# A change to a kernel

A Trainium2 kernel in Tile. Each change is traced through the code before it is run; then its result is given, and at the end why.

## The inputs

From the reference program:

~~~python
D_MODEL = 1024
BATCH = 1
SEQ = 1024
DEPTH = 1
N_MIXERS = 2
N_ATTN_LAYERS = (DEPTH + N_MIXERS - 1) // N_MIXERS
N_FOURIER_LAYERS = DEPTH // N_MIXERS
N_DIFF_HEADS = 8
DIFF_HEAD_DIM = D_MODEL // N_DIFF_HEADS // 2
DIFF_V_DIM = 2 * DIFF_HEAD_DIM
Q_BLOCK = 128
N_FOURIER_GROUPS = 4
FOURIER_GROUP_DIM = D_MODEL // N_FOURIER_GROUPS
N_EXPERT_GROUPS = 4
EXPERTS_PER_GROUP = 4
N_EXPERTS = N_EXPERT_GROUPS * EXPERTS_PER_GROUP
EXPERT_TOP_K = 2
D_EXPERT = D_MODEL // 2
N_ADA = 6
ADA_INIT_SCALE = 0.5
EPS = 1e-6
kernel_name = "hybrid_diffattn_fnet_hmoe_adaln"
_drawn_inputs = setup_inputs
def setup_inputs(seed: int = 0) -> dict:
    key = jax.random.key(seed)
    ks = jax.random.split(key, 24)
    D = D_MODEL
    def nrm(k, shape, scale):
        return jax.random.normal(k, shape, jnp.float32) * scale
    return {
        "x": nrm(ks[0], (BATCH, SEQ, D), 1.0),
        "c": nrm(ks[1], (BATCH, D), 1.0),
        "ada_w": nrm(ks[2], (DEPTH, D, N_ADA * D), ADA_INIT_SCALE * D ** -0.5),
        "ada_b": nrm(ks[3], (DEPTH, N_ADA * D), 0.02),
        "norm_mix": 1.0 + nrm(ks[4], (DEPTH, D), 0.02),
        "norm_ffn": 1.0 + nrm(ks[5], (DEPTH, D), 0.02),
        "attn_w_in": nrm(ks[6], (N_ATTN_LAYERS, D, 3 * D), D ** -0.5),
        "attn_lam_q1": nrm(ks[7], (N_ATTN_LAYERS, DIFF_HEAD_DIM), 0.1),
        "attn_lam_k1": nrm(ks[8], (N_ATTN_LAYERS, DIFF_HEAD_DIM), 0.1),
        "attn_lam_q2": nrm(ks[9], (N_ATTN_LAYERS, DIFF_HEAD_DIM), 0.1),
        "attn_lam_k2": nrm(ks[10], (N_ATTN_LAYERS, DIFF_HEAD_DIM), 0.1),
        "attn_subln": 1.0 + nrm(ks[11], (N_ATTN_LAYERS, DIFF_V_DIM), 0.02),
        "attn_w_out": nrm(ks[12], (N_ATTN_LAYERS, N_DIFF_HEADS * DIFF_V_DIM, D), (N_DIFF_HEADS * DIFF_V_DIM) ** -0.5),
        "fourier_w_in": nrm(ks[13], (N_FOURIER_LAYERS, D, D), D ** -0.5),
        "fourier_w_out": nrm(ks[14], (N_FOURIER_LAYERS, D, D), D ** -0.5),
        "router_group_w": nrm(ks[15], (DEPTH, D, N_EXPERT_GROUPS), D ** -0.5),
        "router_group_b": nrm(ks[16], (DEPTH, N_EXPERT_GROUPS), 0.01),
        "router_expert_w": nrm(ks[17], (DEPTH, D, N_EXPERT_GROUPS, EXPERTS_PER_GROUP), D ** -0.5),
        "router_expert_b": nrm(ks[18], (DEPTH, N_EXPERT_GROUPS, EXPERTS_PER_GROUP), 0.01),
        "expert_w_gate": nrm(ks[19], (DEPTH, N_EXPERTS, D, D_EXPERT), D ** -0.5),
        "expert_w_up": nrm(ks[20], (DEPTH, N_EXPERTS, D, D_EXPERT), D ** -0.5),
        "expert_w_down": nrm(ks[21], (DEPTH, N_EXPERTS, D_EXPERT, D), D_EXPERT ** -0.5),
        "norm_final": 1.0 + nrm(ks[22], (D,), 0.02),
    }
def setup_inputs(seed=0):
    import zlib
    import numpy as np
    out = dict(_drawn_inputs(seed))
    spreads = {}
    factors = {'norm_mix': 8.0,
     'norm_ffn': 5.288,
     'attn_lam_q1': 41.56,
     'attn_lam_k1': 60.744,
     'attn_lam_q2': 8.0,
     'attn_lam_k2': 8.0,
     'attn_subln': 7.882,
     'router_group_b': 8.0,
     'router_expert_b': 8.0,
     'norm_final': 8.038}
    for name, (base, spread) in spreads.items():
        noise = np.random.default_rng([zlib.crc32(name.encode()), seed]).standard_normal(out[name].shape)
        drawn = base * np.exp(spread * noise) if base else spread * noise
        out[name] = __import__('jax').numpy.asarray(drawn.astype(out[name].dtype))
    for name, factor in factors.items():
        out[name] = (out[name] * factor).astype(out[name].dtype)
    return out
~~~

## The kernel

This version passes the check below. Parts that the changes do not touch are left out, as marked.

~~~python
import concourse.bass as bass
import concourse.tile as tile
from concourse import mybir
F32 = mybir.dt.float32
F32R = mybir.dt.float32r
BF = mybir.dt.bfloat16
F16 = mybir.dt.float16
I32 = mybir.dt.int32
AF = mybir.ActivationFunctionType
OP = mybir.AluOpType
AX = mybir.AxisListType
PSUM = bass.MemoryType.PSUM
DRAM = bass.MemoryType.DRAM
P = 128
S = 1024
D = 1024
KT = D // P
TB = S // P
H = 8
DH = 64
G = 4
E = 4
NE = G * E
F = 512
EPS = 1e-6
LAM_INIT = 0.2
PAD_ROWS = P
def f(ap):
    return ap.bitcast(F32)
def build(tc, x, c, ada_w, ada_b, norm_mix, norm_ffn, w_in, lq1, lk1, lq2, lk2, subln, w_out,
          rgw, rgb, rew, reb, wg, wu, wd, norm_final, out, dbg=None):
    nc = tc.nc
    x = x.rearrange("b s d -> (b s) d")
    out = out.rearrange("b s d -> (b s) d")
    ada_w = ada_w[0]
    w_in = w_in[0].rearrange("(k p) n -> p k n", p=P)
    w_out = w_out[0].rearrange("(h p) n -> p h n", p=P)
    def bcast(row):
        return row.to_broadcast([P, row.shape[-1]])
    const = tc.alloc_tile_pool(name="const", bufs=1)
    dram = tc.alloc_tile_pool(name="dram", bufs=1, space=DRAM)
    od = dram.tile([H, P, S], F32, name="od")
# ... lines 43 to 48 stand in the diff
    onesm = const.tile([P, P], F32, name="onesm")
    epst = const.tile([P, 1], F32, name="epst")
    cols = const.tile([P, 40], F32, name="cols")
    scol = const.tile([P, KT], F32, name="scol")
    shcol = const.tile([P, KT], F32, name="shcol")
    gcol = const.tile([P, 1], F32, name="gcol")
    nlam = const.tile([P, 1], F32, name="nlam")
    L = const.tile([P, TB, 20], F32, name="L")
    hpool = tc.alloc_tile_pool(name="hT", bufs=1)
# ... lines 58 to 96 stand in the diff
    nc.scalar.activation(cond, cols[:, 0:8], AF.Exp, scale=-1.0)
    nc.vector.tensor_scalar(cond, cond, 1.0, None, op0=OP.add)
    nc.vector.reciprocal(cond, cond)
    condc = const.tile([P, KT], F32, name="condc")
    nc.vector.tensor_tensor(condc, cond, cols[:, 0:8], op=OP.mult)
    nc.vector.tensor_scalar(gcol, cols[:, 32:33], 1.0 - LAM_INIT, None, op0=OP.mult)
    lsum = st.tile([P, 2], F32, name="lsum")
    for i in range(2):
        lj = st.tile([P, DH], F32, name="lj")
        nc.vector.tensor_tensor(lj, lamv[:, 2 * i], lamv[:, 2 * i + 1], op=OP.mult)
        nc.vector.tensor_reduce(lsum[:, i:i + 1], lj, axis=AX.X, op=OP.add)
# ... lines 108 to 171 stand in the diff
        nc.scalar.activation(a[64:128, 1], pq[64:128], AF.Copy, scale=sc)
# ... lines 173 to 180 stand in the diff
        n = slice(ch * 512, (ch + 1) * 512)
        nc.scalar.copy(b[:, 0, n], pk)
        nc.vector.tensor_tensor(b[0:64, 1, n], pk[0:64], f(b[0:64, 0, n]), op=OP.subtract)
# ... lines 184 to 200 stand in the diff
        b = K[h]
# ... lines 202 to 218 stand in the diff
            r = at.tile([P, 1], F32, name="r", bufs=4)
            nc.vector.reciprocal(r, sm)
# ... lines 221 to 247 stand in the diff
            vk = slice((k % 4) * P, (k % 4) * P + P)
            nc.tensor.matmul(o, v[:, 0, vk], th[:, k], start=(k == 0), stop=False)
            nc.tensor.matmul(o, v[:, 0, vk], tl[:, k], start=False, stop=False)
# ... lines 251 to 256 stand in the diff
        nc.scalar.activation(sq, sq, AF.Exp, scale=-0.5)
# ... lines 258 to 264 stand in the diff
            a = at.tile([P, 512], F32, name="aw2", bufs=2)
            nc.sync.dma_start(a, ada_w[k * P:(k + 1) * P, c0:c0 + 512])
            if k == 0:
# ... lines 268 to 300 stand in the diff
    wpool.release()
    woH = hpool.tile([P, H, D], F32R, name="woH", tag="hH")
    woL = hpool.tile([P, H, D], F32R, name="woL", tag="hL")
    pp = tc.alloc_tile_pool(name="post", bufs=2)
    pps = tc.alloc_tile_pool(name="postp", bufs=2, space=PSUM)
    for h in range(H):
        wr = pp.tile([P, D], F32, name="wr", bufs=3)
        nc.sync.dma_start(wr, w_out[:, h])
        nc.scalar.copy(woH[:, h], wr)
        nc.vector.tensor_tensor(woL[:, h], wr, f(woH[:, h]), op=OP.subtract)
    g1b = pp.tile([P, D], F32, name="g1b", bufs=1)
    sh2b = pp.tile([P, D], F32, name="sh2b", bufs=1)
    s2b = pp.tile([P, D], F32, name="s2b", bufs=1)
    nfb = pp.tile([P, D], F32, name="nfb", bufs=1)
    nc.scalar.dma_start(g1b, bcast(modd[0:1]))
    nc.scalar.dma_start(sh2b, bcast(modd[1:2]))
    nc.scalar.dma_start(s2b, bcast(modd[2:3]))
    nc.scalar.dma_start(nfb, bcast(norm_ffn))
    nc.vector.scalar_tensor_tensor(s2b, s2b, 1.0, nfb, op0=OP.add, op1=OP.mult)
    wr20 = pp.tile([P, KT, 20], F32, name="wr20", bufs=1)
    nc.scalar.dma_start(wr20[:, :, 0:4], rgw[0].rearrange("(k p) g -> p k g", p=P))
    nc.scalar.dma_start(wr20[:, :, 4:20], rew[0].rearrange("(k p) g e -> p k (g e)", p=P))
    br20 = pp.tile([P, 20], F32, name="br20", bufs=1)
    nc.scalar.dma_start(br20[:, 0:4], bcast(rgb))
    nc.scalar.dma_start(br20[:, 4:20], bcast(reb.rearrange("b g e -> b (g e)")))
    zr = pp.tile([P, D], F32, name="zr", bufs=1)
    nc.gpsimd.memset(zr, 0.0)
    nc.scalar.dma_start(h2d[S:S + PAD_ROWS], zr)
    nc.scalar.dma_start(accd[S:S + PAD_ROWS], zr)
    for t in range(TB):
        tk = slice(t * P, (t + 1) * P)
        orw = pp.tile([P, H, P], F32, name="orw")
        nc.sync.dma_start(orw, od.rearrange("h p t -> p h t")[:, :, tk])
        xt = pp.tile([P, D], F32, name="xt")
        nc.sync.dma_start(xt, x[tk])
        oH = pp.tile([P, H, P], F32R, name="oH")
        oL = pp.tile([P, H, P], F32R, name="oL")
        nc.scalar.copy(oH, orw)
        nc.vector.tensor_tensor(oL, orw, f(oH), op=OP.subtract)
        py = pps.tile([P, D], F32, name="py")
        for h in range(H):
            for w, wt, s in ((oH, woH, 0), (oH, woL, 1), (oL, woH, 2)):
                for n in range(2):
                    nc.tensor.matmul(py[:, n * 512:(n + 1) * 512], w[:, h], wt[:, h, n * 512:(n + 1) * 512],
                                     start=(h == 0 and s == 0), stop=(h == H - 1 and s == 2))
        x1 = pp.tile([P, D], F32, name="x1")
        nc.vector.tensor_tensor(x1, py, g1b, op=OP.mult)
        nc.gpsimd.tensor_tensor(x1, x1, xt, op=OP.add)
        nc.sync.dma_start(accd[tk], x1)
        s2 = pp.tile([P, 1], F32, name="s2")
        h2 = pp.tile([P, D], F32, name="h2")
        nc.scalar.activation(h2, x1, AF.Square, accum_out=s2)
        nc.scalar.activation(s2, s2, AF.Ln, scale=1.0 / D, bias=epst)
        nc.scalar.activation(s2, s2, AF.Exp, scale=-0.5)
        nc.vector.scalar_tensor_tensor(h2, x1, s2, s2b, op0=OP.mult, op1=OP.mult)
        nc.gpsimd.tensor_tensor(h2, h2, sh2b, op=OP.add)
        nc.sync.dma_start(h2d[tk], h2)
        h2T = pp.tile([P, KT, P], F32, name="h2T")
        for kk in range(2):
            pt = pps.tile([P, 4, P], F32, name="pt")
            for i in range(4):
                k = kk * 4 + i
                nc.tensor.transpose(pt[:, i], h2[:, k * P:(k + 1) * P], ident)
            nc.scalar.copy(h2T[:, kk * 4:kk * 4 + 4], pt)
        pl = pps.tile([P, 20], F32, name="pl")
        for k in range(KT):
            nc.tensor.matmul(pl, h2T[:, k], wr20[:, k], start=(k == 0), stop=(k == KT - 1))
        nc.vector.tensor_tensor(L[:, t], pl, br20, op=OP.add)
    pps.release()
    pp.release()
    hpool.release()
    mp = tc.alloc_tile_pool(name="moe", bufs=1)
    mps = tc.alloc_tile_pool(name="moep", bufs=1, space=PSUM)
    rt = tc.alloc_tile_pool(name="route", bufs=1)
    WP = {}
    def load_piece(e, i):
        raw = mp.tile([P, 2048], F32, name="wraw", bufs=3)
        if i < 4:
            src = (wg if i % 2 == 0 else wu)[0, e].rearrange("(k p) n -> p k n", p=P)
            hf = i // 2
            nc.sync.dma_start(raw.rearrange("p (k n) -> p k n", k=KT), src[:, :, hf * 256:hf * 256 + 256])
        else:
            src = wd[0, e].rearrange("(t p) n -> p t n", p=P)
            j = (i - 4) * 2
            nc.sync.dma_start(raw.rearrange("p (t n) -> p t n", t=2), src[:, j:j + 2])
        pw = mp.tile([P, 2, 2048], F32R, name="pw", bufs=NPIECE)
        nc.scalar.copy(pw[:, 0], raw)
        nc.vector.tensor_tensor(pw[:, 1], raw, f(pw[:, 0]), op=OP.subtract)
# ... lines 389 to 401 left out
    nc.gpsimd.iota(pj, pattern=[[0, 1]], base=S, channel_multiplier=1, allow_small_or_imprecise_dtypes=True)
    njn = mp.tile([P, 1], F32, name="njn")
    nc.gpsimd.iota(njn, pattern=[[0, 1]], base=0, channel_multiplier=-1, allow_small_or_imprecise_dtypes=True)
    g2b = mp.tile([P, D], F32, name="g2b")
# ... lines 406 to 410 left out
    def onehot_max(name, src, mx):
        v.tensor_reduce(mx, src, axis=AX.X, op=OP.max)
        o = rtile(name, TB, 4)
        wm = rtile(name + "w", TB)
        v.tensor_tensor(o, src, mx[:, :, None].to_broadcast([P, TB, 4]), op=OP.is_equal)
        v.tensor_tensor(o, o, prib, op=OP.mult)
# ... lines 417 to 424 left out
    v.tensor_tensor(ge, gl, gmax[:, :, None].to_broadcast([P, TB, 4]), op=OP.subtract)
    nc.scalar.activation(ge, ge, AF.Exp)
    gw = rtile("gw", TB)
    v.tensor_reduce(gw, ge, axis=AX.X, op=OP.add)
# ... lines 429 to 431 left out
    v.tensor_tensor(t16, el, oGb, op=OP.mult)
    es = rtile("es", TB, E)
    v.tensor_reduce(es, t16.rearrange("p t g e -> p t e g"), axis=AX.X, op=OP.add)
    m1 = rtile("m1", TB)
    o1 = onehot_max("o1", es, m1)
    lim = rtile("lim", TB, E)
    v.tensor_scalar(lim, o1, 0.5, -3.0e38, op0=OP.subtract, op1=OP.mult)
    v.tensor_tensor(es, es, lim, op=OP.min)
    m2 = rtile("m2", TB)
    o2 = onehot_max("o2", es, m2)
    d2 = rtile("d2", TB)
    v.tensor_tensor(d2, m2, m1, op=OP.subtract)
    nc.scalar.activation(d2, d2, AF.Exp)
    w1 = rtile("w1", TB)
    v.tensor_scalar(w1, d2, 1.0, None, op0=OP.add)
    v.reciprocal(w1, w1)
    v.tensor_tensor(w1, w1, gw, op=OP.mult)
    v.tensor_tensor(d2, d2, w1, op=OP.mult)
    ew = rtile("ew", TB, E)
    t4 = rtile("t4", TB, E)
    v.tensor_tensor(ew, o1, w1[:, :, None].to_broadcast([P, TB, E]), op=OP.mult)
    v.tensor_tensor(t4, o2, d2[:, :, None].to_broadcast([P, TB, E]), op=OP.mult)
    v.tensor_tensor(ew, ew, t4, op=OP.add)
    v.tensor_tensor(t4, o1, o2, op=OP.add)
    gates = rtile("gates", TB, G, E)
    v.tensor_tensor(gates, oGb, ew[:, :, None, :].to_broadcast([P, TB, G, E]), op=OP.mult)
    mk = rtile("mk", TB, G, E)
    v.tensor_tensor(mk, oGb, t4[:, :, None, :].to_broadcast([P, TB, G, E]), op=OP.mult)
# ... lines 460 to 467 left out
    v.scalar_tensor_tensor(pos1, ppos, 1.0, mk.rearrange("p t g e -> p t (g e)"), op0=OP.add, op1=OP.mult)
# ... lines 469 to 479 left out
    nc.gpsimd.iota(ti2, pattern=[[P, TB], [0, NE]], base=-S, channel_multiplier=0,
# ... lines 481 to 484 left out
    for i in range(3):
        v.tensor_copy(aux[:, :, :, 3 + i], gr)
        if i < 2:
            v.tensor_tensor(gr, gr, aux[:, :, :, 3 + i], op=OP.subtract)
    rt.release()
    def slots(e, nb, base=None):
        oh = mp.tile([P, TB, 2 * P], BF, name="oh")
        n = nb * P
        for t in range(TB):
            pc = pos1[:, t, e:e + 1]
            if base is None:
                v.tensor_scalar(oh[:, t, :n], io1[:, :n], pc, None, op0=OP.is_equal)
            else:
                v.tensor_scalar(oh[:, t, :n], io1[:, :n], base, pc, op0=OP.add, op1=OP.is_equal)
        pi = mps.tile([P, 2, 6], F32, name="idx")
        for b in range(nb):
# ... lines 501 to 503 left out
        v.tensor_copy(ax[:, :nb], pi[:, :nb])
        tt = mp.tile([P, 2, 4], F32, name="tt", bufs=3)
        idx = mp.tile([P, 2], I32, name="ix", bufs=3)
        v.tensor_scalar(tt[:, :nb, 0], ax[:, :nb, 2], njn, pj, op0=OP.mult, op1=OP.add)
        v.tensor_tensor(tt[:, :nb, 1], ax[:, :nb, 0], ax[:, :nb, 1], op=OP.add)
        v.tensor_tensor(idx[:, :nb], tt[:, :nb, 0], tt[:, :nb, 1], op=OP.add)
        v.tensor_tensor(tt[:, :nb, 2], ax[:, :nb, 3], ax[:, :nb, 4], op=OP.add)
        v.tensor_tensor(tt[:, :nb, 3], tt[:, :nb, 2], ax[:, :nb, 5], op=OP.add)
        return idx, tt
    def gather(idx, b, tag):
        xg = mp.tile([P, D], F32, name=tag)
        nc.gpsimd.indirect_dma_start(out=xg, out_offset=None, in_=h2d,
                                     in_offset=bass.IndirectOffsetOnAxis(ap=idx[:, b:b + 1], axis=0))
        return xg
    def block(e, xg, idx, tt, b):
        XT = mp.tile([P, 2, KT, P], F32R, name="XT")
        for kk in range(2):
            pt = mps.tile([P, 4, P], F32, name="tp", bufs=2)
            for i in range(4):
                k = kk * 4 + i
                nc.tensor.transpose(pt[:, i], xg[:, k * P:(k + 1) * P], ident)
            r = slice(kk * 4, kk * 4 + 4)
            nc.scalar.copy(XT[:, 0, r], pt)
            v.tensor_tensor(XT[:, 1, r], pt, f(XT[:, 0, r]), op=OP.subtract)
        py = mps.tile([P, D], F32, name="py")
        for hf in range(2):
            pg = mps.tile([P, 2, 256], F32, name="gu", bufs=2)
            wv = [WP[e, 2 * hf + i].rearrange("p s (k n) -> p s k n", k=KT) for i in range(2)]
            for k in range(KT):
                for xi, wi in ((0, 0), (0, 1), (1, 0)):
                    for i in range(2):
                        nc.tensor.matmul(pg[:, i], XT[:, xi, k], wv[i][:, wi, k],
                                         start=(k == 0 and xi == 0 and wi == 0 and i == 0),
                                         stop=(k == KT - 1 and xi == 1 and i == 1), skip_group_check=True)
            sl = mp.tile([P, 256], F32, name="sl", bufs=2)
            nc.scalar.activation(sl, pg[:, 0], AF.Silu)
            v.scalar_tensor_tensor(sl, sl, tt[:, b, 3:4], pg[:, 1], op0=OP.mult, op1=OP.mult)
            ph = mps.tile([P, 2, P], F32, name="tp", bufs=2)
            for i in range(2):
                nc.tensor.transpose(ph[:, i], sl[:, i * P:(i + 1) * P], ident)
            hT = mp.tile([P, 2, 2, P], F32R, name="hid", bufs=2)
            nc.scalar.copy(hT[:, 0], ph)
            v.tensor_tensor(hT[:, 1], ph, f(hT[:, 0]), op=OP.subtract)
            wv = WP[e, 4 + hf].rearrange("p s (t n) -> p s t n", t=2)
            for i in range(2):
                for xi, wi in ((0, 0), (0, 1), (1, 0)):
                    for n in range(2):
                        ns = slice(n * 512, (n + 1) * 512)
                        nc.tensor.matmul(py[:, ns], hT[:, xi, i], wv[:, wi, i, ns],
                                         start=(hf == 0 and i == 0 and xi == 0 and wi == 0),
                                         stop=(hf == 1 and i == 1 and xi == 1))
        yo = mp.tile([P, D], F32, name="yo", bufs=2)
        v.tensor_tensor(yo, py, g2b, op=OP.mult)
        nc.gpsimd.indirect_dma_start(out=accd, out_offset=bass.IndirectOffsetOnAxis(ap=idx[:, b:b + 1], axis=0),
                                     in_=yo, in_offset=None, compute_op=OP.add)
    for i in range(6):
        load_piece(0, i)
    nxt = slots(0, 2)
    xg0, xg1 = gather(nxt[0], 0, "xa"), gather(nxt[0], 1, "xb")
    bs = mp.tile([P, 1], F32, name="bs")
    for e in range(NE):
        idx, tt = nxt
        block(e, xg0, idx, tt, 0)
        cur1 = xg1
        if e + 1 < NE:
            nxt = slots(e + 1, 2)
            xg0 = gather(nxt[0], 0, "xa")
        n = nc.values_load(cnt[0:1, e:e + 1], min_val=0, max_val=S)
        with tc.If(n > P):
            block(e, cur1, idx, tt, 1)
            with tc.If(n > 2 * P):
                v.memset(bs, float(2 * P))
                with tc.For_i(2 * P, n, P):
                    ix, tx = slots(e, 1, base=bs)
                    xc = gather(ix, 0, "xc")
                    block(e, xc, ix, tx, 0)
                    v.tensor_scalar(bs, bs, float(P), None, op0=OP.add)
        if e + 1 < NE:
            xg1 = gather(nxt[0], 1, "xb")
            for i in range(6):
                load_piece(e + 1, i)
    mps.release()
    mp.release()
    fp = tc.alloc_tile_pool(name="fin", bufs=3)
    nfin = fp.tile([P, D], F32, name="nfin", bufs=1)
    nc.scalar.dma_start(nfin, bcast(norm_final.rearrange("(b n) -> b n", b=1)))
    for t in range(TB):
        xa = fp.tile([P, D], F32, name="xa")
        nc.sync.dma_start(xa, accd[t * P:(t + 1) * P])
        jk = fp.tile([P, D], F32, name="jk")
        s3 = fp.tile([P, 1], F32, name="s3")
        nc.scalar.activation(jk, xa, AF.Square, accum_out=s3)
        nc.scalar.activation(s3, s3, AF.Ln, scale=1.0 / D, bias=epst)
# ... lines 597 to 602 stand in the diff
_INS = ["x", "c", "ada_w", "ada_b", "norm_mix", "norm_ffn", "attn_w_in", "attn_lam_q1", "attn_lam_k1",
        "attn_lam_q2", "attn_lam_k2", "attn_subln", "attn_w_out", "router_group_w", "router_group_b",
        "router_expert_w", "router_expert_b", "expert_w_gate", "expert_w_up", "expert_w_down", "norm_final"]
def kernel(**inputs):
    import numpy as np
    import concourse.bacc as bacc
    from concourse.bass_utils import run_bass_kernel_spmd
    nc = bacc.Bacc("TRN2", target_bir_lowering=False, num_devices=1)
    arrays, args = {}, []
    for name in _INS:
        a = np.ascontiguousarray(inputs[name])
        arrays["in_" + name] = a
        args.append(nc.dram_tensor("in_" + name, a.shape, mybir.dt.from_np(a.dtype), kind="ExternalInput").ap())
    o = nc.dram_tensor("out_0", (1, S, D), F32, kind="ExternalOutput").ap()
    with tile.TileContext(nc) as tc:
        build(tc, *args, o)
    r = run_bass_kernel_spmd(nc, [arrays], core_ids=[0])
    return r.results[0]["out_0"]
~~~

## The check

Each version is built for the chip and then run in the instruction-level simulator with its race detector on. The run must end, and the outputs must be finite and agree with the reference within bounds. A version can fail by a data race, a semaphore race, a deadlock, NaN or inf, wrong values, a read of memory that it has not written, or a refusal by the build. The simulator fills memory that was never written with NaN and refuses most reads of bytes that still belong to an earlier tile. Tile gives a tile its slot at its first write; tiles of one tag take their slots in the order in which the code first writes them, while other ready work may be reordered; a deadlock over slots is found when the kernel is built.

## Change 1, to the kernel above

~~~diff
--- before.py
+++ after.py
@@ -43,6 +43,8 @@
     h2d = dram.tile([S + PAD_ROWS, D], F32, name="h2d")
     accd = dram.tile([S + PAD_ROWS, D], F32, name="accd")
     modd = dram.tile([4, D], F32, name="modd")
+    pe_order = tc.manual_schedule(engines={mybir.EngineType.PE})
+    pe_order.__enter__()
     nc.scalar.preload_act_table_set("natural_log_exp_and_others")
     ident = const.tile([P, P], F32, name="ident")
     ones = const.tile([P, P], F32, name="ones")
@@ -58,39 +60,72 @@
     hH = hpool.tile([P, KT, S], F32R, name="hH", tag="hH")
     hL = hpool.tile([P, KT, S], F32R, name="hL", tag="hL")
     wpool = tc.alloc_tile_pool(name="w", bufs=2)
+    WB = 2
     negd_pool = tc.alloc_tile_pool(name="negd", bufs=1)
     negd = negd_pool.tile([P, 1920], F16, name="negd")
+    ps = tc.alloc_tile_pool(name="ps", bufs=1, space=PSUM)
     st = tc.alloc_tile_pool(name="start", bufs=1)
-    stp = tc.alloc_tile_pool(name="startp", bufs=1, space=PSUM)
+    def ps_s():
+        return ps.tile([P, S], F32, name="S", bufs=2)
+    def ps_mm():
+        return ps.tile([P, 512], F32, name="mm", bufs=2)
+    def ps_tp():
+        return ps.tile([P, 4, P], F32, name="tp")
+    def ps_av():
+        return ps.tile([P, 512], F32, name="av")
     rows = st.tile([40, P], F32, name="rows")
     nc.sync.dma_start(rows[0:8], c.rearrange("b (k p) -> (b k) p", p=P))
     nc.sync.dma_start(rows[8:16], norm_mix.rearrange("b (k p) -> (b k) p", p=P))
     nc.sync.dma_start(rows[16:32], ada_b[:, 0:2 * D].rearrange("b (k p) -> (b k) p", p=P))
     nc.sync.dma_start(rows[32:33], subln)
-    xs = st.tile([P, TB, D], F32, name="xs")
-    xv = x.rearrange("(t p) d -> p t d", p=P)
-    aw = {}
-    for k in range(KT):
-        aw[k] = st.tile([P, 2 * D], F32, name="aw", bufs=3)
-        nc.sync.dma_start(aw[k], ada_w[k * P:(k + 1) * P, 0:2 * D])
-        if k % 2 == 1:
-            t = k - 1
-            nc.sync.dma_start(xs[:, t:t + 2], xv[:, t:t + 2])
     lamv = st.tile([P, 4, DH], F32, name="lamv")
     for i, a in enumerate((lq1, lk1, lq2, lk2)):
         nc.scalar.dma_start(lamv[:, i], bcast(a))
-    xT = st.tile([P, KT, S], F32, name="xT")
-    dist = xT.rearrange("p k s -> p (k s)")[:, 0:1920]
-    dneg = xT.rearrange("p k s -> p (k s)")[:, 2048:2048 + 1920]
+    xs = st.tile([P, TB, D], F32, name="xs")
+    xv = x.rearrange("(t p) d -> p t d", p=P)
+    for t in range(0, TB, 2):
+        nc.sync.dma_start(xs[:, t:t + 2], xv[:, t:t + 2])
+    NQ = 4
+    QC = D // NQ
+    KQ = KT // NQ
+    adv = ada_w.rearrange("(k p) n -> p k n", p=P)
+    aw = {}
+    def load_aw(qt):
+        for kh in range(2):
+            a = st.tile([P, KT // 2, 2, QC], F32, name="aw", bufs=3)
+            aw[qt, kh] = a
+            for j in range(2):
+                c0 = j * D + qt * QC
+                nc.sync.dma_start(a[:, :, j], adv[:, kh * 4:kh * 4 + 4, c0:c0 + QC])
+    load_aw(0)
+    Q, K, V = {}, {}, {}
+    WS = {}
+    def load_split(h, m, lo=None, pool=None):
+        raw = wpool.tile([P, KT, P], F32, name="wraw", bufs=2)
+        n0 = m * D + h * P
+        nc.sync.dma_start(raw, w_in[:, :, n0:n0 + P])
+        nb = 1 if pool else 2
+        wh = (pool or wpool).tile([P, KT, P], F32R, name="wh", bufs=nb)
+        wl = (pool or wpool).tile([P, KT, P], F32R, name="wl", bufs=nb)
+        nc.scalar.copy(wh, raw)
+        (lo or nc.gpsimd).tensor_tensor(wl, raw, f(wh), op=OP.subtract)
+        WS[h, m] = (wh, wl)
+    for m in (1, 0):
+        load_split(0, m, nc.vector)
+    load_aw(1)
+    load_split(0, 2, nc.vector, st)
+    for qt in range(2, NQ):
+        load_aw(qt)
+    dist = st.tile([P, 1920], F32, name="dist")
     nc.gpsimd.iota(dist, pattern=[[-1, 1920]], base=896, channel_multiplier=1,
                    allow_small_or_imprecise_dtypes=True)
     nc.gpsimd.memset(ones, 1.0)
     nc.gpsimd.memset(onesm, 1.0 / P)
     nc.gpsimd.memset(epst, EPS)
     nc.vector.tensor_scalar(ident, dist[:, 896:896 + P], 0.0, None, op0=OP.is_equal)
-    nc.vector.tensor_scalar(dneg, dist, -1.0, None, op0=OP.mult)
-    nc.vector.tensor_tensor(negd, dist, dneg, op=OP.min)
-    pc = stp.tile([P, 40], F32, name="pc")
+    nc.scalar.activation(dist, dist, AF.Abs)
+    nc.gpsimd.tensor_scalar(negd, dist, -1.0, None, op0=OP.mult)
+    pc = ps_tp().rearrange("p a b -> p (a b)")
     nc.tensor.transpose(pc[:, 0:33], rows[0:33], ident[0:33, 0:33])
     nc.vector.tensor_copy(cols[:, 0:33], pc[:, 0:33])
     cond = st.tile([P, KT], F32, name="cond")
@@ -108,64 +143,73 @@
     nc.scalar.activation(lsum, lsum, AF.Exp)
     nc.vector.tensor_tensor(nlam, lsum[:, 1:2], lsum[:, 0:1], op=OP.subtract)
     nc.vector.tensor_scalar(nlam, nlam, LAM_INIT, None, op0=OP.subtract)
-    macc = st.tile([P, 2 * D], F32, name="macc")
-    for k in range(KT):
-        if k == 0:
-            nc.vector.tensor_scalar(macc, aw[k], condc[:, 0:1], None, op0=OP.mult)
-        else:
-            nc.vector.scalar_tensor_tensor(macc, aw[k], condc[:, k:k + 1], macc, op0=OP.mult, op1=OP.add)
+    xT = st.tile([P, KT, S], F32, name="xT")
     ss = st.tile([P, TB], F32, name="ss")
+    rst = st.tile([P, TB], F32, name="rst")
     for t in range(TB):
         junk = st.tile([P, D], F32, name="junk")
         nc.scalar.activation(junk, xs[:, t], AF.Square, accum_out=ss[:, t:t + 1])
-    rst = st.tile([P, TB], F32, name="rst")
-    nc.scalar.activation(rst, ss, AF.Ln, scale=1.0 / D, bias=epst)
-    nc.scalar.activation(rst, rst, AF.Exp, scale=-0.5)
-    for t in range(TB):
-        nc.gpsimd.tensor_scalar(xs[:, t], xs[:, t], rst[:, t:t + 1], None, op0=OP.mult)
-    for th in range(2):
+        if t % 2 == 1:
+            r = slice(t - 1, t + 1)
+            nc.scalar.activation(rst[:, r], ss[:, r], AF.Ln, scale=1.0 / D, bias=epst)
+            nc.scalar.activation(rst[:, r], rst[:, r], AF.Exp, scale=-0.5)
+            for u in (t - 1, t):
+                nc.gpsimd.tensor_scalar(xs[:, u], xs[:, u], rst[:, u:u + 1], None, op0=OP.mult)
+    for th in range(4):
         for k in range(KT):
-            pt = stp.tile([P, 4, P], F32, name="pt", bufs=4)
-            for t in range(4):
-                nc.tensor.transpose(pt[:, t], xs[:, th * 4 + t, k * P:(k + 1) * P], ident)
-            dst = xT[:, k, th * 512:(th + 1) * 512].rearrange("p (t q) -> p t q", q=P)
-            nc.scalar.copy(dst, pt)
-    pm = stp.tile([P, 16], F32, name="pm")
-    for j in range(16):
-        nc.tensor.matmul(pm[:, j:j + 1], macc[:, j * P:(j + 1) * P], ones[:, 0:1], start=True, stop=True)
-    nc.vector.tensor_tensor(shcol, pm[:, 0:8], cols[:, 16:24], op=OP.add)
-    nc.vector.tensor_tensor(scol, pm[:, 8:16], cols[:, 24:32], op=OP.add)
-    nc.vector.scalar_tensor_tensor(scol, scol, 1.0, cols[:, 8:16], op0=OP.add, op1=OP.mult)
-    for k in range(KT):
-        nc.scalar.activation(hH[:, k], xT[:, k], AF.Identity, scale=scol[:, k:k + 1], bias=shcol[:, k:k + 1])
-        nc.vector.tensor_scalar(xT[:, k], xT[:, k], scol[:, k:k + 1], shcol[:, k:k + 1], op0=OP.mult, op1=OP.add)
-        nc.vector.tensor_tensor(hL[:, k], xT[:, k], f(hH[:, k]), op=OP.subtract)
-    stp.release()
+            if k % 2 == 0:
+                pt = (ps_tp() if (k // 2) % 2 == 0 else ps_av().rearrange("p (a b) -> p a b", b=P))
+            for t in range(2):
+                nc.tensor.transpose(pt[:, (k % 2) * 2 + t], xs[:, th * 2 + t, k * P:(k + 1) * P], ident)
+            if k % 2 == 1:
+                dst = xT[:, k - 1:k + 1, th * 256:(th + 1) * 256].rearrange("p k (t q) -> p k t q", q=P)
+                src = pt.rearrange("p (k t) q -> p k t q", k=2)
+                if (k // 2) % 2 == 0:
+                    nc.scalar.copy(dst, src)
+                else:
+                    nc.vector.tensor_copy(dst, src)
+    chains = {}
+    def mod_quarter(qt):
+        macc = st.tile([P, 2, QC], F32, name="macc", bufs=2)
+        for k in range(KT):
+            a = aw[qt, k // 4][:, k % 4]
+            if k == 0:
+                nc.vector.tensor_scalar(macc, a, condc[:, 0:1], None, op0=OP.mult)
+            else:
+                nc.vector.scalar_tensor_tensor(macc, a, condc[:, k:k + 1], macc, op0=OP.mult, op1=OP.add)
+        pm = ps_av()
+        for j in range(2):
+            for i in range(KQ):
+                nc.tensor.matmul(pm[:, j * KQ + i:j * KQ + i + 1], macc[:, j, i * P:(i + 1) * P], ones[:, 0:1],
+                                 start=True, stop=True)
+        r = slice(qt * KQ, (qt + 1) * KQ)
+        nc.vector.tensor_tensor(shcol[:, r], pm[:, 0:KQ], cols[:, 16 + qt * KQ:16 + (qt + 1) * KQ], op=OP.add)
+        nc.vector.tensor_tensor(scol[:, r], pm[:, KQ:2 * KQ], cols[:, 24 + qt * KQ:24 + (qt + 1) * KQ], op=OP.add)
+        nc.vector.scalar_tensor_tensor(scol[:, r], scol[:, r], 1.0, cols[:, 8 + qt * KQ:8 + (qt + 1) * KQ],
+                                       op0=OP.add, op1=OP.mult)
+        for k in range(qt * KQ, (qt + 1) * KQ):
+            nc.scalar.activation(hH[:, k], xT[:, k], AF.Identity, scale=scol[:, k:k + 1], bias=shcol[:, k:k + 1])
+            nc.gpsimd.tensor_scalar(xT[:, k], xT[:, k], scol[:, k:k + 1], shcol[:, k:k + 1], op0=OP.mult, op1=OP.add)
+            nc.vector.tensor_tensor(hL[:, k], xT[:, k], f(hH[:, k]), op=OP.subtract)
+    def chain_mm(pq, h, m, ch, k):
+        wh, wl = WS[h, m]
+        n = slice(ch * 512, (ch + 1) * 512)
+        for i, (w, t) in enumerate(((wh, hH), (wh, hL), (wl, hH))):
+            nc.tensor.matmul(pq, w[:, k], t[:, k, n], start=(k == 0 and i == 0), stop=(k == KT - 1 and i == 2))
+            yield
+    for qt in range(NQ):
+        mod_quarter(qt)
+        if qt == 0:
+            qp, vp = ps_s(), ps_s()
+            chains = {(1, 0): ps_mm(), (1, 1): ps_mm(), (0, 0): qp[:, 0:512], (0, 1): qp[:, 512:1024],
+                      (2, 0): vp[:, 0:512], (2, 1): vp[:, 512:1024]}
+        for k in range(qt * KQ, (qt + 1) * KQ):
+            for (m, ch), pq in chains.items():
+                for _ in chain_mm(pq, 0, m, ch, k):
+                    pass
     st.release()
-    at = tc.alloc_tile_pool(name="attn", bufs=1)
-    ps = tc.alloc_tile_pool(name="ps", bufs=1, space=PSUM)
-    Q, K, V = {}, {}, {}
-    WS = {}
-    def load_split(h, m):
-        raw = wpool.tile([P, KT, P], F32, name="wraw", bufs=2)
-        n0 = m * D + h * P
-        nc.sync.dma_start(raw, w_in[:, :, n0:n0 + P])
-        wh = wpool.tile([P, KT, P], F32R, name="wh", bufs=2)
-        wl = wpool.tile([P, KT, P], F32R, name="wl", bufs=2)
-        nc.scalar.copy(wh, raw)
-        nc.gpsimd.tensor_tensor(wl, raw, f(wh), op=OP.subtract)
-        WS[h, m] = (wh, wl)
-    def proj(h, m, ch):
-        wh, wl = WS[h, m]
-        pq = ps.tile([P, 512], F32, name="mm", bufs=2)
-        n = slice(ch * 512, (ch + 1) * 512)
-        for k in range(KT):
-            nc.tensor.matmul(pq, wh[:, k], hH[:, k, n], start=(k == 0), stop=False)
-            nc.tensor.matmul(pq, wh[:, k], hL[:, k, n], start=False, stop=False)
-            nc.tensor.matmul(pq, wl[:, k], hH[:, k, n], start=False, stop=(k == KT - 1))
-        return pq
-    def proj_q(h, ch):
-        pq = proj(h, 0, ch)
+    at = tc.alloc_tile_pool(name="attn", bufs=1, reuse_waits="tile")
+    def evac_q(h, ch, pq):
         sc = DH ** -0.5 * 2.0 ** (h + 1)
         a = at.tile([P, 2, 512], F32R, name="Q", bufs=3)
         nc.scalar.activation(a[0:64, 0], pq[0:64], AF.Copy, scale=sc)
@@ -173,8 +217,7 @@
         nc.vector.scalar_tensor_tensor(a[64:128, 0], pq[0:64], sc, f(a[0:64, 0]), op0=OP.mult, op1=OP.subtract)
         nc.vector.scalar_tensor_tensor(a[0:64, 1], pq[64:128], sc, f(a[64:128, 1]), op0=OP.mult, op1=OP.subtract)
         Q[h, ch] = a
-    def proj_k(h, ch):
-        pk = proj(h, 1, ch)
+    def evac_k(h, ch, pk):
         if ch == 0:
             K[h] = at.tile([P, 3, S], F32R, name="K", bufs=2)
         b = K[h]
@@ -184,17 +227,56 @@
         nc.vector.tensor_tensor(b[64:128, 2, n], pk[64:128], f(b[64:128, 0, n]), op=OP.subtract)
         nc.gpsimd.tensor_copy(b[64:128, 1, n], f(b[0:64, 0, n]))
         nc.gpsimd.tensor_copy(b[0:64, 2, n], f(b[64:128, 0, n]))
-    def proj_v(h, ch):
-        pv = proj(h, 2, ch)
+    def evac_v(h, ch, pv):
         vt = at.tile([P, 512], F32, name="vt")
         nc.scalar.copy(vt, pv)
-        pt = ps.tile([P, 512], F32, name="mm", bufs=2)
+        return vt
+    def finish_v(h, ch, vt):
+        pt = ps_mm()
         for i in range(4):
             nc.tensor.transpose(pt[:, i * P:(i + 1) * P], vt[:, i * P:(i + 1) * P], ident)
+            yield
         v = at.tile([P, 2, 512], F32R, name="V", bufs=4)
         nc.scalar.copy(v[:, 0], pt)
         nc.vector.tensor_tensor(v[:, 1], pt, f(v[:, 0]), op=OP.subtract)
         V[h, ch] = v
+    def mm_gen(h, m, ch):
+        if ch == 0:
+            load_split(h, m)
+        pq = ps_mm()
+        for k in range(KT):
+            yield from chain_mm(pq, h, m, ch, k)
+        return pq
+    def qkv_gen(h):
+        for ch in range(2):
+            pq = yield from mm_gen(h, 1, ch)
+            evac_k(h, ch, pq)
+        for ch in range(2):
+            pq = yield from mm_gen(h, 0, ch)
+            evac_q(h, ch, pq)
+        vt = []
+        pq = yield from mm_gen(h, 2, 0)
+        vt = evac_v(h, 0, pq)
+        pq = ps_mm()
+        for k in range(KT):
+            if k == 4:
+                yield from finish_v(h, 0, vt)
+            yield from chain_mm(pq, h, 2, 1, k)
+        vt = evac_v(h, 1, pq)
+        for _ in range(6):
+            yield None
+        yield from finish_v(h, 1, vt)
+    fill_q = []
+    def fill(n):
+        while n > 0 and fill_q:
+            try:
+                next(fill_q[0])
+                n -= 1
+            except StopIteration:
+                fill_q.pop(0)
+    def drain():
+        while fill_q:
+            fill(1000)
     def qk(h, qb):
         ch, qo = divmod(qb, 4)
         a = Q[h, ch]
@@ -202,17 +284,21 @@
         q = slice(qo * P, (qo + 1) * P)
         slope = 2.0 ** -(h + 1)
         es, rs = [], []
+        sps = [ps_s(), ps_s()]
         for m in range(2):
-            sp = ps.tile([P, S], F32, name="S", bufs=2)
-            lo, hi = (0, 64) if m == 0 else (64, 128)
             for kc in range(2):
                 n = slice(kc * 512, (kc + 1) * 512)
-                nc.tensor.matmul(sp[:, n], a[:, m, q], b[:, 1 + m, n], start=True, stop=False)
-                nc.tensor.matmul(sp[:, n], a[lo:hi, m, q], b[lo:hi, 0, n], start=False, stop=True)
+                nc.tensor.matmul(sps[m][:, n], a[:, m, q], b[:, 1 + m, n], start=True, stop=False)
+        for kc in range(2):
+            for m in range(2):
+                n = slice(kc * 512, (kc + 1) * 512)
+                r = slice(64 * m, 64 * m + 64)
+                nc.tensor.matmul(sps[m][:, n], a[r, m, q], b[r, 0, n], start=False, stop=True)
+        for m in range(2):
             e = at.tile([P, S], F32, name="E", bufs=4)
             mn = at.tile([P, 1], F32, name="mn", bufs=4)
             w0 = 896 - P * qb
-            nc.vector.tensor_tensor_reduce(out=e, in0=sp, in1=negd[:, w0:w0 + S], op0=OP.add, op1=OP.min,
+            nc.vector.tensor_tensor_reduce(out=e, in0=sps[m], in1=negd[:, w0:w0 + S], op0=OP.add, op1=OP.min,
                                            scale=-slope, scalar=3.0e38, accum_out=mn)
             sm = at.tile([P, 1], F32, name="sm", bufs=4)
             nc.scalar.activation(e, e, AF.Exp, bias=mn, scale=-1.0, accum_out=sm)
@@ -221,27 +307,28 @@
             es.append(e)
             rs.append(r)
         r2 = at.tile([P, 1], F32, name="r2", bufs=4)
+        nc.gpsimd.tensor_scalar(es[0], es[0], rs[0], None, op0=OP.mult)
         nc.vector.tensor_tensor(r2, rs[1], nlam, op=OP.mult)
-        nc.gpsimd.tensor_scalar(es[0], es[0], rs[0], None, op0=OP.mult)
         nc.vector.scalar_tensor_tensor(es[0], es[1], r2, es[0], op0=OP.mult, op1=OP.add)
         return es[0]
     AT = {}
-    def tr(h, qb, a):
+    def tr(h, qb, a, nf):
         if qb % 2 == 0:
             AT[h, qb // 2] = (at.tile([P, KT, 256], F32R, name="aH", bufs=2),
                               at.tile([P, KT, 256], F32R, name="aL", bufs=2))
         th, tl = AT[h, qb // 2]
         q = slice((qb % 2) * P, (qb % 2) * P + P)
         for kk in range(2):
-            pt = ps.tile([P, 4, P], F32, name="tp", bufs=1)
+            pt = ps_tp()
             for i in range(4):
                 k = kk * 4 + i
                 nc.tensor.transpose(pt[:, i], a[:, k * P:(k + 1) * P], ident)
             nc.scalar.copy(th[:, kk * 4:kk * 4 + 4, q], pt)
             nc.vector.tensor_tensor(tl[:, kk * 4:kk * 4 + 4, q], pt, f(th[:, kk * 4:kk * 4 + 4, q]), op=OP.subtract)
+            fill(nf)
     def av(h, qp):
         th, tl = AT[h, qp]
-        po = ps.tile([P, 512], F32, name="av")
+        po = ps_av()
         o = po[:, 0:256]
         for k in range(KT):
             v = V[h, k // 4]
@@ -251,6 +338,7 @@
             nc.tensor.matmul(o, v[:, 1, vk], th[:, k], start=False, stop=(k == KT - 1))
         sq = at.tile([P, 256], F32, name="sq", bufs=2)
         nc.scalar.activation(sq, o, AF.Square)
+        fill(6)
         ms = po[:, 256:512]
         nc.tensor.matmul(ms, onesm, sq, start=True, stop=True)
         nc.scalar.activation(sq, ms, AF.Ln, bias=epst)
@@ -258,7 +346,7 @@
         on = at.tile([P, 256], F32, name="on", bufs=2)
         nc.vector.scalar_tensor_tensor(on, o, gcol, sq, op0=OP.mult, op1=OP.mult)
         nc.sync.dma_start(od[h, :, qp * 256:(qp + 1) * 256], on)
-    def mod_piece(j):
+    def mod_sum(j):
         c0 = 2 * D + j * 512
         acc = at.tile([P, 512], F32, name="macc2")
         for k in range(KT):
@@ -268,33 +356,57 @@
                 nc.vector.tensor_scalar(acc, a, condc[:, 0:1], None, op0=OP.mult)
             else:
                 nc.vector.scalar_tensor_tensor(acc, a, condc[:, k:k + 1], acc, op0=OP.mult, op1=OP.add)
-        pr = ps.tile([P, 512], F32, name="mm", bufs=2)
-        nc.tensor.matmul(pr, ones, acc, start=True, stop=True)
         bb = at.tile([1, 512], F32, name="bb", tag="aw2", bufs=2)
         nc.sync.dma_start(bb, ada_b[:, c0:c0 + 512])
+        return acc, bb
+    def mod_row(j, acc, bb):
+        pr = ps_mm()
+        nc.tensor.matmul(pr, ones, acc, start=True, stop=True)
         nc.vector.tensor_tensor(bb, pr[0:1], bb, op=OP.add)
         nc.sync.dma_start(modd[j // 2:j // 2 + 1, (j % 2) * 512:(j % 2) * 512 + 512], bb)
-    steps = [(proj_k, 1, 0), (proj_k, 1, 1), (proj_v, 2, 0), (proj_v, 2, 1), (proj_q, 0, 0), (proj_q, 0, 1)]
-    for i, (fn, m, ch) in enumerate(steps):
-        if ch == 0:
-            load_split(0, m)
-        fn(0, ch)
-    for h in range(H):
-        prev = None
-        for qb in range(8):
-            a = qk(h, qb)
-            if h + 1 < H and qb < 6:
-                fn, m, ch = steps[qb]
-                if ch == 0:
-                    load_split(h + 1, m)
-                fn(h + 1, ch)
-            tr(h, qb, a)
-            if qb % 2 == 1:
-                av(h, qb // 2)
-        if h < 7:
-            mod_piece(h)
-            if h == 6:
-                mod_piece(7)
+        yield
+    evac_k(0, 0, chains[1, 0])
+    evac_k(0, 1, chains[1, 1])
+    evac_q(0, 0, chains[0, 0])
+    evac_q(0, 1, chains[0, 1])
+    v0 = evac_v(0, 0, chains[2, 0])
+    for _ in finish_v(0, 0, v0):
+        pass
+    v0 = evac_v(0, 1, chains[2, 1])
+    for _ in finish_v(0, 1, v0):
+        pass
+    seq = [(h, qb) for h in range(H) for qb in range(8)]
+    A = {}
+    A[seq[0]] = qk(*seq[0])
+    mods = {}
+    pend = None
+    post = None
+    for i, (h, qb) in enumerate(seq):
+        if qb == 0:
+            drain()
+            if h + 1 < H:
+                fill_q.append(qkv_gen(h + 1))
+                mods[h] = mod_sum(h)
+        if qb == 6 and h + 1 < H:
+            fill_q.append(mod_row(h, *mods[h]))
+        fill(4)
+        if qb == 7 and h + 1 < H:
+            drain()
+        if i + 1 < len(seq):
+            A[seq[i + 1]] = qk(*seq[i + 1])
+        if h == 0 and qb == 0:
+            fill(8)
+        if pend:
+            av(*pend)
+            pend = None
+        fill(4)
+        tr(h, qb, A[h, qb], 3)
+        if qb % 2 == 1:
+            pend = (h, qb // 2)
+    m7 = mod_sum(7)
+    av(*pend)
+    for _ in mod_row(7, *m7):
+        pass
     at.release()
     ps.release()
     negd_pool.release()
@@ -597,6 +709,7 @@
         nc.scalar.activation(s3, s3, AF.Exp, scale=-0.5)
         v.scalar_tensor_tensor(jk, xa, s3, nfin, op0=OP.mult, op1=OP.mult)
         nc.scalar.dma_start(out[t * P:(t + 1) * P], jk)
+    pe_order.__exit__(None, None, None)
     fp.release()
     dram.release()
     const.release()
~~~

### Trace

1. The hunks in order.
 - `manual_schedule(engines={PE})` opened near the top and closed before `fp.release()`.
 - Start phase: pool `ps` (tags S, mm, tp, av) replaces `stp`. `aw` becomes [P,4,2,256] with 3 slots. Head 0's weights load early, V's into `st`. `dist` gets its own tile and `negd` is formed by Abs.
 - Modulation: `macc`, `pm`, `shcol`, `scol`, `hH`, `hL` by quarters, with six projection chains interleaved.
 - Attention: evacuations split from matmuls, generators `qkv_gen`/`fill`/`drain`, `qk` reordered and issued one step ahead, `av` delayed through `pend`, `mod_piece` split into `mod_sum`/`mod_row`.
 - `at` gains `reuse_waits="tile"`.

2. PSUM space. S takes 2 × 4 KiB, four banks; mm takes two; tp and av take one each. That is eight of eight. `stp` is gone, and `postp` comes after `ps.release()`.

3. SBUF in the start phase is tight, so bytes per partition, small tiles padded to 32.
 - const: 3×512 + cols 160 + L 640 + six small tiles at 32 = 2528.
 - hpool 65536; wpool 6×4096 = 24576; negd 3840. Subtotal 96480.
 - st: rows 512, lamv 1024, xs 32768, aw 24576, wh and wl 8192, dist 7680, cond and lsum 64, lj 256, xT 32768, ss and rst 64, junk 4096, macc 2×2048 = 4096. Subtotal 116096.
 - Total 212576. The Trainium skill's SBUF page gives 224 KiB less 16 KiB, which is 212992. It fits, by a few hundred bytes. The later `at` pool totals about 115200, below `st`.

4. Are the values of `negd` and `ident` kept? `ident` compares `dist[:, 896:1024]`, which is p − j, with zero before `activation(dist, dist, AF.Abs)` overwrites it. Tile orders that write after the read. Then −1·|d| equals the old min(d, −d). The operands are SBUF, which GpSimd may use.

5. Transposes. For th=0, k=0 fills `pt[:, 0:2]` and k=1 fills `pt[:, 2:4]`, with tokens t=0,1. `dst = xT[:, k - 1:k + 1, 0:256]` viewed as p k t q matches `src`. The last trip, th=3, k=7, covers xs tiles 6 and 7 and columns 768 to 1023. All of xT is written before a read. Every `xs[:, u]` is scaled after its pair's `rst` is formed.

6. Modulation. For qt=0, `a` is [P,2,256] from columns 0 and 1024. `pm` columns 0,1 are shift and 2,3 are scale, added to cols 16:18 and 24:26. For qt=3, columns 768 and 1792 give cols 22:24 and 30:32, with norm 14:16. Each `pm` column is one start/stop matmul, so a later clear of the bank's bits costs no partial sum. `xT[:, k]` is rewritten by GpSimd with the affine; the ScalarE read precedes it and the subtraction follows it.

7. Can the aw slots stop PE, now held to code order? Tiles (0,0), (0,1), (1,0) fill three slots, and (1,1) waits for readers of (0,0). Those are VectorE ops of `mod_quarter(0)`, needing only `condc`, from the first transpose. V's raw load comes after in the code, and PE needs it only in qt 0's chains, after those reads. Quarter 3's tiles wait on quarters 1 and 2, whose chains come earlier. No cycle.

8. Six open chains: K in two mm banks, Q in the halves of one S tile, V in the halves of the other. A half is 512 fp32, one bank. Does one chain's start clear another? The PSUM page limits the clear to the output's bank, and all six differ. `pm` uses the av bank. All eight k are issued, with stop at k=7. `st.release()` follows the last chain, so V's weights live long enough.

9. First evacuations. `evac_k` frees both mm tiles, `evac_q` and `evac_v` free S. vt has one slot: the second `evac_v` waits for four transposes issued earlier. `qk(0,0)` can then take both S slots.

10. `qk` order. Four full-row matmuls start four banks, then 64-row matmuls alternate rows 0:64 and 64:128. The PSUM page names two row tiles in one bank as a collision. Here m=0 always writes `sps[0]` and m=1 `sps[1]`, which share no bank. Closed.

11. Lookahead. E has 4 slots and each `qk` takes two. In trip i, `qk(i+1)` needs slots last read by `tr(i-1)`, issued in trip i−1, or by the combine in `qk(i-1)`, issued before that. S slots free after VectorE reads of `qk(i)`, which need E slots of i−2. Both look backwards in PE order.

12. Does the generator finish before its outputs are used? Yields per head: 48 K, 48 Q, 24 V0, 28 V1 with the inner transposes, 6 blanks, 4 transposes: 158. Normal fills through qb=6 give 7×14 plus four `av` fills of 6, 122; four more at qb=7 give 126. `drain()` there issues the rest before `qk(h+1, 0)`. For head 0 the fill differs slightly and the same drain closes it.

13. Slot rotation.
 - Q has 3: `Q(h+1,1)` replaces `Q(h,0)`, last read by `qk(h,3)` in trip qb=2. Its evacuation is after yield 96, in trip 5.
 - K has 2: `K(h+1)` replaces `K(h-1)`, finished in trip (h−1,6).
 - V has 4: `V(h+1,0)` replaces `V(h-1,0)`, last read by `av(h-1,3)` in trip (h,0), while the write comes at the drain.
 - aH/aL have 2: the pending `av` precedes the even trip's `tr`.
 - mm: V1's `pq` is written before the inner `pt`; V0's `pq` has already gone to vt.
 - wh/wl: each new load waits for chains two loads back, issued earlier.

14. `mod_sum` holds `bb` in an aw2 slot until `mod_row`. Is the next sum starved? `mod_row(h)` is drained at (h,7), before `mod_sum(h+1)`. Heads 0 to 6 plus the final `mod_row(7)` write all eight halves of `modd`; the final `av` covers (7,3).

15. In `av`, `ms` starts in the bank that holds `o`. Only bits are cleared, `o` is complete, and Square has read it; its data stay for the final multiply. The extra `fill(6)` writes mm banks only.

16. Later phases under PE code order. In `block`, transposes, gate/up, `ph`, and down matmuls each need earlier results; `slots(e+1)` stands before the `If` and needs none of its results. Some routing lines are left out. How the builder treats `manual_schedule` across `If`, and `reuse_waits="tile"`, is not shown.

17. Weighing: no fault was followed to a failure. The riskiest places are the start phase's SBUF total, closed by 212576 under about 208 KiB, and PE's fixed order over rotating slots, closed by `drain()` at qb=7 and the delayed `av` before `tr`. The forecast is a pass, with residual doubt over the space and the two builder options.

Verdict before the run: it passes the check (chance of passing: 79 in 100).

### Result

The version passed the check.

## Why change 1 passed

A near version deadlocked:

~~~text
DeadlockException: Deadlock detected!
Tile wh_130 (needed by I-132, InstTensorCopy from kernel.py::106) is waiting for a slot of tag 'wh' (without tag= or offset=, a tile's tag is its name) of pool 'w' (bufs=2); all of that tag's slots are held by wh_115, wh_121.
Tile wraw_853 (needed by I-854, InstDMACopy from kernel.py::103) is waiting for a slot of tag 'wraw' (without tag= or offset=, a tile's tag is its name) of pool 'w' (bufs=2); all of that tag's slots are held by wraw_128, wraw_639.
[cut]
~~~

From that version to this one:

~~~diff
--- before.py
+++ after.py
@@ -92,16 +92,20 @@
     aw = {}
     def load_aw(qt):
-        aw[qt] = st.tile([P, KT, 2, QC], F32, name="aw", bufs=2)
-        for j in range(2):
-            nc.sync.dma_start(aw[qt][:, :, j], adv[:, :, j * D + qt * QC:j * D + qt * QC + QC])
+        for kh in range(2):
+            a = st.tile([P, KT // 2, 2, QC], F32, name="aw", bufs=3)
+            aw[qt, kh] = a
+            for j in range(2):
+                c0 = j * D + qt * QC
+                nc.sync.dma_start(a[:, :, j], adv[:, kh * 4:kh * 4 + 4, c0:c0 + QC])
     load_aw(0)
     Q, K, V = {}, {}, {}
     WS = {}
-    def load_split(h, m, lo=None):
+    def load_split(h, m, lo=None, pool=None):
         raw = wpool.tile([P, KT, P], F32, name="wraw", bufs=2)
         n0 = m * D + h * P
         nc.sync.dma_start(raw, w_in[:, :, n0:n0 + P])
-        wh = wpool.tile([P, KT, P], F32R, name="wh", bufs=WB)
-        wl = wpool.tile([P, KT, P], F32R, name="wl", bufs=WB)
+        nb = 1 if pool else 2
+        wh = (pool or wpool).tile([P, KT, P], F32R, name="wh", bufs=nb)
+        wl = (pool or wpool).tile([P, KT, P], F32R, name="wl", bufs=nb)
         nc.scalar.copy(wh, raw)
         (lo or nc.gpsimd).tensor_tensor(wl, raw, f(wh), op=OP.subtract)
@@ -110,5 +114,5 @@
         load_split(0, m, nc.vector)
     load_aw(1)
-    load_split(0, 2, nc.vector)
+    load_split(0, 2, nc.vector, st)
     for qt in range(2, NQ):
         load_aw(qt)
@@ -169,8 +173,9 @@
         macc = st.tile([P, 2, QC], F32, name="macc", bufs=2)
         for k in range(KT):
+            a = aw[qt, k // 4][:, k % 4]
             if k == 0:
-                nc.vector.tensor_scalar(macc, aw[qt][:, k], condc[:, 0:1], None, op0=OP.mult)
+                nc.vector.tensor_scalar(macc, a, condc[:, 0:1], None, op0=OP.mult)
             else:
-                nc.vector.scalar_tensor_tensor(macc, aw[qt][:, k], condc[:, k:k + 1], macc, op0=OP.mult, op1=OP.add)
+                nc.vector.scalar_tensor_tensor(macc, a, condc[:, k:k + 1], macc, op0=OP.mult, op1=OP.add)
         pm = ps_av()
         for j in range(2):
@@ -383,6 +388,4 @@
                 fill_q.append(qkv_gen(h + 1))
                 mods[h] = mod_sum(h)
-                if h == 6:
-                    mods[7] = None
         if qb == 6 and h + 1 < H:
             fill_q.append(mod_row(h, *mods[h]))
~~~

The easiest place to break is the three weight pairs of head 0. `chains` holds K, Q and V together, and the loop issues all six at one `k` before the next, PE being held to code order. So the pairs for m=1, 0 and 2 are all needed until the last `k`, while tag `wh` of pool `w` has two slots.

In the near version `load_split(0, 2, nc.vector)` asked pool `w` for a third `wh`. Its slot could come free only after a K or Q chain ended, and PE reaches that point only past V's matmuls at the first `k`, which need that tile. The message shows it: wh_130 waits, held by wh_115 and wh_121, the two pairs loaded before it, K's and Q's. The wait of wraw_853 on wraw_128 and wraw_639 is likely a consequence: V's raw is not released until its split runs.

Here `load_split(0, 2, nc.vector, st)` puts V's pair in `st` with one buffer each, kept until `st.release()` after the last chain. The room comes from `aw`: two slots of 16384 bytes become three of 8192, saving 8192, exactly the new pair. The rule, that a slot is reused only after its tile's readers, comes from the message and the code.

The trace in hindsight. The recounts agree: 212576 bytes against about 208 KiB, 158 yields, 126 normal fills. Step 8 comes closest to the cause, with "V's weights live long enough", and step 13 adds that each load waits on chains two loads back. Neither says that three pairs are live at once over two slots, so the crucial interleaving was not tested. Step 16 rested on left-out routing lines and on unprinted behaviour of `manual_schedule` and `reuse_waits`. The pass settles for this build the space doubt and that those two options are accepted. Step 10's row-tile question on the chip is not run.

To carry over. When chains are interleaved under a fixed PE order, count the operand tiles live until the last step against the tag's `bufs`; one too many deadlocks the build.
